# A change to a kernel

A Trainium2 kernel in raw Bass. Each change is traced through the code before it is run; then its result is given, and at the end why.

## The inputs

From the reference program:

~~~python
D_MODEL = 1024
BATCH = 1
SEQ = 512
DEPTH = 1
F32 = jnp.float32
EPS = 1e-6
MEM_LEN = 256
GRID_W = 64
CONV_W = 3
ML_HEADS = 4
ML_HEAD_DIM = 128
ML_WIDTH = ML_HEADS * ML_HEAD_DIM
ML_CHUNK = 64
NA_HEADS = 8
NA_HEAD_DIM = 64
NA_WIDTH = NA_HEADS * NA_HEAD_DIM
NA_WIN_ROWS_MAX = 8
NA_WIN_COLS = 16
XA_HEADS = 4
XA_HEAD_DIM = 128
XA_WIDTH = XA_HEADS * XA_HEAD_DIM
N_BRANCHES = 3
D_FF = 2816
IN_SPLITS = (ML_WIDTH, ML_WIDTH, ML_WIDTH, ML_WIDTH, 4 * ML_HEADS, 3 * NA_WIDTH, XA_WIDTH, N_BRANCHES * D_MODEL)
IN_WIDTH = sum(IN_SPLITS)
NEG_INIT = -1e30
DEPTH_2 = 2
N_A = DEPTH_2 // 2
N_B = DEPTH_2 - N_A
N_HEADS = 16
HEAD_DIM = D_MODEL // N_HEADS
Q_BLOCK = 128
_drawn_inputs = setup_inputs
def setup_inputs(seed=0):
    out = dict(first_inputs(seed))
    for name, value in second_inputs(seed + 1).items():
        if name != "x":
            out[name + "_2"] = value
    return out
def setup_inputs(seed=0):
    import zlib
    import numpy as np
    out = dict(_drawn_inputs(seed))
    spreads = {}
    factors = {'b_ml_igate': 8.0,
     'b_ml_conv': 7.156,
     'ml_norm_g': 2.826,
     'na_rpb': 5.397,
     'mem_norm_g': 8.0,
     'b_merge_gate': 8.0,
     'b_ffn_conv': 4.186,
     'attn_norm_2': 3.394,
     'ffn_norm_2': 5.395,
     'kv_norm_2': 28.728,
     'k_norm_2': 32.707,
     'q_norm_2': 27.253}
    for name, (base, spread) in spreads.items():
        noise = np.random.default_rng([zlib.crc32(name.encode()), seed]).standard_normal(out[name].shape)
        drawn = base * np.exp(spread * noise) if base else spread * noise
        out[name] = __import__('jax').numpy.asarray(drawn.astype(out[name].dtype))
    for name, factor in factors.items():
        out[name] = (out[name] * factor).astype(out[name].dtype)
    return out
~~~

## The kernel

This version passes the check below. Parts that the changes do not touch are left out, as marked.

~~~python
import numpy as np
import concourse.bass as bass
from concourse import mybir
F32 = mybir.dt.float32
F32R = mybir.dt.float32r
ALU = mybir.AluOpType
ACT = mybir.ActivationFunctionType
AX = mybir.AxisListType
P = 128
D = 1024
KB = D // P
S = 512
# ... lines 13 to 22 left out
ML_H, XA_H, FA_PAIRS, NA_PAIRS = 4, 4, 8, 4
# ... lines 24 to 38 left out
SLOTS = []
for _un in ("naq", "nak", "nav", "xq"):
    SLOTS.append(((_un, 0), None))
_na = [[("naq", _p + 1), ("nak", _p + 1), ("nav", _p + 1), (("xq", 1), ("memk", 0), ("memk", 2))[_p]] for _p in range(3)]
_na.append([("memv", 0), ("gate", 0), ("memv", 2), ("xq", 2)])
for _p, _units in enumerate(_na):
    for _s, _un in enumerate(_units):
        SLOTS.append((_un, ("na", _p, _s)))
        if _un[0] in ("memk", "memv"):
            SLOTS.append(((_un[0], _un[1] + 1), None))
for _j, _un in enumerate((("xq", 3), ("mlq", 0), ("mlk", 0), ("mlv", 0), ("mlo", 0), ("mlq", 1), ("mlk", 1),
                          ("mlv", 1))):
    SLOTS.append((_un, ("xa", _j // 4, _j % 4)))
for _j, _un in enumerate((("mlo", 1), ("mg", 0), ("mg", 1), ("mg", 2))):
    SLOTS.append((_un, ("ml", 0, _j)))
for _h in range(2):
    for _s, _un in enumerate(("mlq", "mlk", "mlv", "mlo")):
        SLOTS.append(((_un, _h + 2), ("ml", _h + 1, _s)))
for _j in range(6):
    SLOTS.append((("mg", _j + 3), ("ml", 3, _j) if _j < 4 else ("end", 4, _j - 4)))
# ... lines 59 to 69 left out
UNITS = [u for u, _ in SLOTS if u is not None]
UIDX = {u: n for n, u in enumerate(UNITS)}
NATT = len(UNITS)
BIAS_AFTER = {("xq", 0): 0, ("nav", 1): 1, ("naq", 3): 2, ("memk", 2): 3}
BIAS_UNITS = {UIDX[_u] + _v: (_p, _v) for _u, _p in BIAS_AFTER.items() for _v in range(3)}
FIRST_COLS = 2 * KB
START_ORDER = ([(0, "h", (0, 1)), (0, "w", (0, 1)), (0, "h", (2,)), (0, "l", (0,)), (0, "h", (3,)), (0, "w", (2, 3)),
                (0, "l", (1,)), (1, "h", (0, 1, 2, 3)), (1, "l", (0, 1))]
               + [_e for _k in (4, 5) for _e in
                  ((0, "l", (_k - 2,)), (1, "l", (_k - 2,)), (0, "h", (_k,)), (0, "w", (_k,)), (1, "h", (_k,)))]
# ... lines 80 to 85 left out
STEPS = [s for _, s in SLOTS if s is not None and s[0] in ("xa", "na")]
# ... lines 87 to 98 left out
GATE_T = [_un for _un, _ in SLOTS].index(("gate", 0))
_prev = None
for _t, (_un, _st) in enumerate(SLOTS):
    _ex = [("ht", _st[1] - 1)] if 2 in finishing(_st) else []
    if _prev is not None and _prev[0] in ("memv", "nav", "mlv"):
# ... lines 104 to 126 left out
                                         else ("k", "q", "ks", "g", "qs"))} for p in range(FA_PAIRS)}
FA_UNITS = [("q", "g", "k") if p == FA_LAST else ("k", "q", "g") for p in range(FA_PAIRS)]
FA_SLOTS = 3 * FA_PAIRS
FA_PARTS = (((3, 0),), ((2, 0),), ((1, 0), (0, 2 * P)))
FA_N = (4 * P, 3 * P, 3 * P)
# ... lines 132 to 137 stand in the diff
for _n, _nu, _no in (("bout", 8, 8), ("up2", 44, 44), ("down2", 24, 8)):
    U[_n], O[_n] = _u, _o
    _u, _o = _u + _nu, _o + _no
NUNITS = _u
HALF = ("mlq", "mlk", "mlo", "mg")
SPL = {"x": 0, "mem": 8, "out": 16, "down0": 24, "aout": 32, "down1": 40, "bout": 48}
NORM = {"x": 0, "mem": 1, "out": 2, "down0": 3, "aout": 4, "down1": 5, "bout": 6}
def two_blocks(nc, A, out):
    line = 512
    top = [(nc.sbuf_base + 63) // 64 * 64]
    def fixed(name, shape, dt=F32):
        t = nc.alloc_sbuf_tensor_at(name, shape, dt, offset=top[0])
# ... lines 150 to 152 left out
        top[0] += (n + 31) // 32 * 32
# ... lines 154 to 157 left out
    MX = fixed("MX", [P, 4])
    NX = fixed("NX", [P, 4])
    RS = fixed("RS", [P, 4])
    RI = fixed("RI", [P, 4])
    ND = fixed("ND", [P, 2 * TB])
# ... lines 163 to 168 stand in the diff
    RAW = fixed("RAW", [P, NSLOT, UW])
    WH = fixed("WH", [P, NSLOT, UW], F32R)
    WL = fixed("WL", [P, NSLOT, UW], F32R)
    R = fixed("R", [P, S])
    RM = fixed("RM", [P, M])
    SS = fixed("SS", [P, S])
    at_sq = top[0]
    SQ = fixed("SQ", [P, S])
    at_ta = top[0]
    TA = fixed("TA", [P, S])
    TC = fixed("TC", [P, S])
    TD = fixed("TD", [P, S])
    at_te = top[0]
    TE = fixed("TE", [P, S])
    SQL = nc.alloc_sbuf_tensor_at("SQL", [P, S], F32R, offset=at_ta)
    SSH = nc.alloc_sbuf_tensor_at("SSH", [P, S], F32R, offset=at_sq)
    SSL = nc.alloc_sbuf_tensor_at("SSL", [P, S], F32R, offset=at_te)
# ... lines 186 to 193 left out
    zone = (top[0] + line - 1) // line * line
    assert zone + 91 * 1024 <= nc.sbuf_usable_end, (zone, nc.sbuf_usable_end)
    def at(name, kib, shape, dt=F32):
        n = 4
        for d in shape[1:]:
            n *= d
        assert kib * 1024 + n <= 91 * 1024
        return nc.alloc_sbuf_tensor_at(name, shape, dt, offset=zone + int(kib * 1024))
    Y = at("Y", 0, [P, 12, S])
    MEMT = at("MEMT", 0, [P, KB, M])
    SX = at("SX", 24, [P, 2, S])
    PT = at("PT", 28, [P, 2, S])
# ... lines 206 to 213 stand in the diff
    XQ = at("XQ", 70, [P, 4, S])
    MK = at("MK", 78, [P, 4, M])
    MV = at("MV", 82, [P, MB, 4 * P])
    GT = at("GT", 0, [64, 4, S])
    UE = at("UE", 54, [P, ML_H, 2, S])
# ... lines 219 to 249 left out
    bank = [nc.alloc_psum_tensor(f"bank{b}", [P, S], F32) for b in range(8)]
    LB = bank[0:2]
    SB = bank[2:4]
# ... lines 253 to 257 left out
    sem = nc.alloc_semaphore
    raw_full = [sem(f"raw_full{s}") for s in range(NSLOT)]
    hi_ready, lo_ready, unit_done = sem("hi_ready"), sem("lo_ready"), sem("unit_done")
    lin_free = sem("lin_free")
    first_lo = [sem("first_lo0"), sem("first_lo1")]
    par_ready = sem("par_ready")
    steady = sem("steady")
    par_rest = sem("par_rest")
    x_in, par_in, mem_in, consts, masks = [sem(f"x_in{h}") for h in range(4)], sem("par_in"), [sem(f"mem_in{h}") for h in range(2)], sem("consts"), sem("masks")
    sq_ready, split_ready, parted = sem("sq_ready"), sem("split_ready"), sem("parted")
    xh_ready, x_sum = sem("xh_ready"), sem("x_sum")
    fin_sum = sem("fin_sum")
    norm_sum, r_ready = sem("norm_sum"), sem("r_ready")
    epi_done, half_act, v_src, v_ready = sem("epi_done"), sem("half_act"), sem("v_src"), sem("v_ready")
    extra_full = sem("extra_full")
    vn_in = [sem("vn_in0"), sem("vn_in1")]
    s_full, s_read, mx_ready, p_exp, p_ready = (sem(n) for n in ("s_full", "s_read", "mx_ready", "p_exp", "p_ready"))
    t_full, t_out, pv_done, o_free = sem("t_full"), sem("t_out"), sem("pv_done"), sem("o_free")
    bias_in = [sem("bias_in0"), sem("bias_in1")]
    bias_ready = sem("bias_ready")
# ... lines 278 to 283 stand in the diff
    conv_ready, glu_ready, ff_ready, ffh_ready, ffl_ready = (
        sem(n) for n in ("conv_ready", "glu_ready", "ff_ready", "ffh_ready", "ffl_ready"))
    a_ready, ah_ready, al_ready = sem("a_ready"), sem("ah_ready"), sem("al_ready")
    fgate_dve, fgate_act, fc_out = sem("fgate_dve"), sem("fgate_act"), sem("fc_out")
    cb_in = [sem("cb_in0"), sem("cb_in1")]
    q_raw, q_sq, q_lo, q_sum, q_rs, fg_ready = (
        sem(n) for n in ("q_raw", "q_sq", "q_lo", "q_sum", "q_rs", "fg_ready"))
    col_sum, v_full, f_v, f_g, f_epi = (sem(n) for n in ("col_sum", "v_full", "f_v", "f_g", "f_epi"))
    fs_full, fs_read, fp_exp, fp_ready, ft_full, ft_out, fpv, fo_free, fy = (
        sem(n) for n in ("fs_full", "fs_read", "fp_exp", "fp_ready", "ft_full", "ft_out", "fpv", "fo_free",
                         "fy"))
    f_mask = sem("f_mask")
    oh_ready, ol_ready, bout_read = sem("oh_ready"), sem("ol_ready"), sem("bout_read")
    out_done = sem("out_done")
    def col(name, n=0, rows=slice(0, P)):
        return PAR[rows, bass.ds(COL[name] + n, 1)]
    def turn_of(g, j):
        return slice(2 * (g % 2) + j, 2 * (g % 2) + j + 1)
# ... lines 302 to 330 left out
    def _(sp):
        def load(u0, j, i, per, src, width):
            s = (u0 + j) % NSLOT
            if u0 + j >= NSLOT:
                sp.wait_ge(lo_ready, i * per + (u0 + j - NSLOT + 1))
            sp.dma_start(RAW[:, s, 0:width], src).then_inc(raw_full[s], 16)
        def stream(name, w, iters, per):
            with sp.Fori(0, iters) as i:
                for j in range(per):
                    load(U[name], j, i, per, w[bass.ds(i * per + j, 1), :, :].rearrange("o p n -> p (o n)"), UW)
        def stream_down(name, w):
            with sp.Fori(0, 2) as i:
# ... lines 343 to 347 left out
        def load_x(n):
            sp.dma_start(X[:, 2 * n:2 * n + 2, :], A["x"][:, 2 * n:2 * n + 2, :]).then_inc(x_in[n], 16)
        for u in range(NATT):
            load(0, u, 0, 0, A["w_att"][u, :, :], UW)
            if u < 2:
                load_x(2 * u)
                load_x(2 * u + 1)
            if u == 3:
                sp.dma_start(PAR[:, FIRST_COLS:NCOL], A["par"][:, FIRST_COLS:NCOL]).then_inc(par_rest, 16)
            if UNITS[u] in BIAS_AFTER:
                p = BIAS_AFTER[UNITS[u]]
                if p >= 2:
                    sp.wait_ge(s_read, 2 * (SIDX[("na", p - 2, 3)] + 1))
                for j in range(2):
                    sp.dma_start(BN[p % 2][j][:, :, :], A["rpb"][p, :, j, :, :]).then_inc(bias_in[p % 2], 16)
            if u == 3:
                for h in range(2):
                    b = slice(h * KB // 2, (h + 1) * KB // 2)
                    sp.dma_start(MEMT[:, b, :], A["mem"][:, b, :]).then_inc(mem_in[h], 16)
            heads = {("mlk", 1): (0, 1), ("mg", 0): (2, 3)}.get(UNITS[u], ())
            if heads:
                if heads[0] == 0:
                    sp.wait_ge(gates_out, 16)
                    sp.wait_ge(o_free, NA_PAIRS)
                for h in heads:
                    for d in range(2):
                        row = gates_d[0, 32 * d + h, :]
                        sp.dma_start(UE[:, h, d, :], row.partition_broadcast(P)).then_inc(ue_in, 16)
        for j, (kind, n, b) in enumerate(MRG):
# ... lines 377 to 382 stand in the diff
        stream("ain", A["w_ain"], 6, 4)
        stream("aout", A["w_aout"], 2, 4)
        stream("up1", A["w_up1"], 11, 4)
        stream_down("down1", A["w_down1"])
        load(U["f"], 0, 0, 0, A["w_f"], UW)
        for n in range(2 * 4):
            load(U["fv"], n, 0, 0, A["w_fv"][n, :, :], UW)
        def row_biases(pp):
            if pp == 0:
                sp.wait_ge(fc_out, 16)
            if pp >= 2:
                sp.wait_ge(fs_read, 2 * FA_G * (pp - 1))
            for h in range(2):
                sp.dma_start(CB[:, pp % 2, h, :], fc_d[2 * pp + h, :].partition_broadcast(P))\
# ... lines 397 to 407 left out
        for n in range(KB):
            sp.wait_ge(lin_free, O["down2"] + n + 3)
            sp.dma_start(out[n, :, :], X[:, n, :]).then_inc(out_done, 16)
        sp.wait_ge(out_done, 16 * KB)
    @block.gpsimd
    def _(pool):
        def lo(u0, j, i, per):
# ... lines 415 to 417 left out
            for c in range(parts):
                w = slice(c * UW // LO_PARTS, (c + 1) * UW // LO_PARTS)
                last = nc.gpsimd.tensor_tensor(WL[:, s, w], RAW[:, s, w], WH[:, s, w].bitcast(F32), ALU.subtract)
# ... lines 421 to 423 left out
        def lo_forget():
# ... lines 425 to 427 left out
            nc.gpsimd.tensor_tensor(w[:, :, 32:48], raw[:, :, 0:16], w[:, :, 0:16].bitcast(F32), ALU.subtract)\
# ... lines 429 to 433 left out
        for t, v in ((TA[:, 0:P], 1.0), (TA[:, P:2 * P], 0.0), (IDN[:], 0.0), (LO[:], 1.0), (UP[:], 1.0), (EPSC[:], EPS), (ZERO[:], 0.0)):
            nc.gpsimd.memset(t, v).then_inc(consts, 1)
        pool.wait_ge(consts, 7)
        nc.gpsimd.tensor_copy(ONER[:], TA[:, 0:P])
        nc.gpsimd.memset(EPSC[:, 1:2], EPS * EPS)
        nc.gpsimd.memset(TA[0:64, P:P + 64], 1.0)
        pool.drain()
        nc.gpsimd.memset(TA[64:128, P + 64:2 * P], 1.0)
        pool.drain()
        nc.gpsimd.tensor_copy(BLK[:], TA[:, P:2 * P])
# ... lines 444 to 450 left out
        for u in range(NATT):
            lo(0, u, 0, 0)
            if u in BIAS_UNITS:
# ... lines 454 to 458 left out
                            "p (c r) -> p c r", r=ROWS)
                        nc.gpsimd.affine_select(
                            out=r, in_=r, compare_op=ALU.is_ge, fill=NEG, base=base + step * ROWS * first,
                            pattern=[[step * ROWS, count], [0, ROWS]], channel_multiplier=-step)
                select(0, 8 if v == 0 else 16, ROWS * (8 - 8 * v) + ROWS - 1, 1)
# ... lines 464 to 469 stand in the diff
                    .then_inc(yl_ready, 1)
        for j in range(len(MRG)):
            lo(U["merge"], j, 0, 0)
        los("out", 2, 4)
        los("up0", 11, 4)
# ... lines 475 to 483 left out
        def f_masks(pp, g):
# ... lines 485 to 489 left out
            b = slice((3 - g) * P, (4 - g) * P)
# ... lines 491 to 497 left out
        def lo_parted(n):
            s = (U["bout"] + n) % NSLOT
            pool.wait_ge(hi_ready, U["bout"] + n + 1)
            for w in [slice(c * 2 * P, min((c + 1) * 2 * P, KEND)) for c in range(LO_PARTS)]:
                nc.gpsimd.tensor_tensor(WL[:, s, w], RAW[:, s, w], WH[:, s, w].bitcast(F32), ALU.subtract)
            nc.gpsimd.tensor_tensor(WEL[:, n, :], RAW[:, s, KEND:UW], WEH[:, n, :].bitcast(F32), ALU.subtract)\
# ... lines 504 to 514 left out
    def _(act):
        A_ = nc.scalar.activation
        def hi(u0, j, i, per):
            if not isinstance(i, int) or u0 + j + i * per < NUNITS:
# ... lines 519 to 522 left out
                w = slice(0, width(u0 + j))
                A_(WH[:, s, w], RAW[:, s, w], ACT.Copy).then_inc(hi_ready, 1)
# ... lines 525 to 542 left out
        def x_hi(n):
            if n % 2 == 0:
                act.wait_ge(x_in[n // 2], 16)
            A_(XH[:, n, :], X[:, n, :], ACT.Identity, scale=col("mix_g", n)).then_inc(xh_ready, 1)
        def x_square(n):
            if n >= 2:
                act.wait_ge(x_sum, n - 1)
            A_(SB[n % 2][:], X[:, n, :], ACT.Square).then_inc(sq_ready, 1)
# ... lines 551 to 564 left out
        for t, (un, st) in enumerate(SLOTS):
            u = UIDX[un] if un else None
# ... lines 567 to 581 left out
            m = 0 if st == LAST_STEP else 4 * st[1] + st[2] + 1 if st and st[0] == "ml" else 4 * ML_H
            if m < 4 * ML_H:
# ... lines 584 to 592 left out
                for d in range(2):
                    w = slice(P * s, S) if d == 0 else slice(0, P * (s + 1))
                    A_(SXM[m % 2][:, d, w], UE[:, h, d, w], ACT.Relu, bias=UT[:, s, 32 * d + h:32 * d + h + 1])
                act.drain()
                for d in range(2):
                    w = slice(P * s, S) if d == 0 else slice(0, P * (s + 1))
# ... lines 599 to 604 left out
            for ts in lagging(st, 1):
                g = SIDX[ts]
                for j in range(2):
# ... lines 608 to 610 left out
                    A_(half_of(PT, g, j), TRB[j][:, 0:M], ACT.Copy).then_inc(t_out, 1)
            for n in MEM_SPLIT.get(t, ()):
                mem_split(n)
            for n in YH_SLOT.get(st, ()):
                if n < 8:
                    if n == 0:
                        act.wait_ge(mpv_done, 4 * (ML_H - 1))
                    if n == 7:
                        act.wait_ge(y_done, ML_H - 1)
                    A_(YH[n][:], Y[:, n, :], ACT.Copy).then_inc(yh_ready, 1)
                else:
                    if n == 8:
                        act.wait_ge(mpv_done, 4 * ML_H)
                    A_(YH[n][:], Y[:, n, :], ACT.Identity, scale=col("mlg", n - 8)).then_inc(yh_ready, 1)
            if 1 in finishing(st):
# ... lines 626 to 629 left out
                    A_(SQ[:, q * P:(q + 1) * P], HQ[:, q, :], ACT.Square, accum_out=HS[:, q:q + 1])
                act.drain()
                A_(HS[:], HS[:], ACT.Ln, scale=1.0 / P, bias=EPSC[:, 0:1])
                act.drain()
                A_(HS[:], HS[:], ACT.Exp, scale=-0.5)
                act.drain()
# ... lines 636 to 641 stand in the diff
                if un[0] == "mlo":
                    A_(SO[:, un[1] % 2, :], TA[:], ACT.Tanh, scale=0.5).then_inc(y_arg, 1)
                elif un[0] == "mg":
                    q = un[1]
                    c = (2 - q % 3) * KB + q // 3
                    A_(EG[q][:], TA[:], ACT.Tanh, scale=0.5, bias=HB[:, c:c + 1])\
                        .then_inc(y_arg, 1)
                else:
                    A_(TA[:], TC[:], ACT.Tanh, scale=0.5).then_inc(y_arg, 1)
# ... lines 651 to 667 left out
        act.wait_ge(y_done, ML_H)
        A_(YH[11][:], Y[:, 11, :], ACT.Identity, scale=col("mlg", 3)).then_inc(yh_ready, 1)
        done = 0
        for j, (kind, n, b) in enumerate(MRG):
            hi(U["merge"], j + AHEAD, 0, 0)
            if kind == "mg":
# ... lines 674 to 676 left out
                A_(EG[(3 * n + b) % EARLY][:], TA[:], ACT.Tanh, scale=0.5, bias=HB[:, c:c + 1]).then_inc(mg_act, 1)
            elif b == 2:
                act.wait_ge(mrg, n + 1)
                A_(GH[n][:], TA[:], ACT.Copy).then_inc(mrg_hi, 1)
# ... lines 681 to 719 left out
        def up(name, l, iters, fn):
            with act.Fori(0, iters) as i:
                for n in range(2):
                    hi(U[name], 2 * n + AHEAD, i, 4)
                    act.wait_ge(conv_ready, i * 2 + (FB * l + n + 1))
                    A_(TD[:], TC[:], fn).then_inc(glu_ready, 1)
                    hi(U[name], 2 * n + 1 + AHEAD, i, 4)
                    act.wait_ge(ff_ready, i * 2 + (FB * l + n + 1))
                    A_(blk(FH, i * 2 + n), TA[:], ACT.Copy).then_inc(ffh_ready, 1)
# ... lines 729 to 731 left out
        with act.Fori(0, 2) as i:
            for n in range(4):
# ... lines 734 to 736 left out
                A_(blk(AH, i * 4 + n), TA[:], ACT.Copy).then_inc(ah_ready, 1)
# ... lines 738 to 754 left out
        def o_split(n):
# ... lines 756 to 758 left out
            A_(AH[:, n, :], FY[:, n, :], ACT.Copy).then_inc(oh_ready, 1)
        def hi_parted(n):
# ... lines 761 to 766 left out
            A_(WEH[:, n, :], RAW[:, s, KEND:UW], ACT.Copy).then_inc(hi_ready, 1)
        def hi_behind(n):
# ... lines 769 to 771 left out
            A_(WH[:, s, :], RAW[:, s, :], ACT.Copy).then_inc(hi_ready, 1)
# ... lines 773 to 801 left out
        def turned(pp, g):
            c = FA_G * pp + g
            for j in range(2):
# ... lines 805 to 807 left out
                A_(FP[:, j, 0:FA_N[g]], TRB[j][:, 0:FA_N[g]], ACT.Copy).then_inc(ft_out, 1)
# ... lines 809 to 875 left out
    def _(dve):
        v = nc.vector
        def split(src, n, name, g, h, l, width=S, acc=SS):
            c = SPL[name] + n
            dve.wait_ge(sq_ready, c + 1)
            v.tensor_tensor(acc[:, 0:width], acc[:, 0:width], (SQ, TE)[c % 2][:, 0:width], ALU.add)
            v.scalar_tensor_tensor(out=l, in0=src, scalar=g, in1=h.bitcast(F32), op0=ALU.mult,
                                   op1=ALU.subtract).then_inc(split_ready, 1)
# ... lines 884 to 889 left out
        def x_lo(n):
            dve.wait_ge(xh_ready, n + 1)
            v.scalar_tensor_tensor(out=XL[:, n, :], in0=X[:, n, :], scalar=col("mix_g", n),
                                   in1=XH[:, n, :].bitcast(F32), op0=ALU.mult, op1=ALU.subtract)\
                .then_inc(split_ready, 1)
        def x_add(n):
            dve.wait_ge(sq_ready, n + 1)
            v.tensor_tensor(SS[:], SS[:], SB[n % 2][:], ALU.add).then_inc(x_sum, 1)
# ... lines 898 to 907 left out
        mlg = PAR[:, COL["mlg"]:COL["mlg"] + ML_H]
# ... lines 909 to 927 left out
        def conv3(c, taps, n, bias, off):
            mid = 0 - off
            w = [col(x, n) for x in taps]
            if bias is not None:
                v.tensor_scalar(TC[:], c[:], w[mid], col(bias, n), ALU.mult, ALU.add)
            else:
                v.tensor_scalar(TC[:], c[:], w[mid], None, ALU.mult)
            last = None
            for k in range(3):
# ... lines 937 to 940 left out
                if d < 0:
                    last = v.scalar_tensor_tensor(out=TC[:, -d:S], in0=c[:, 0:S + d], scalar=w[k],
                                                  in1=TC[:, -d:S], op0=ALU.mult, op1=ALU.add)
                else:
                    last = v.scalar_tensor_tensor(out=TC[:, 0:S - d], in0=c[:, d:S], scalar=w[k],
                                                  in1=TC[:, 0:S - d], op0=ALU.mult, op1=ALU.add)
# ... lines 947 to 954 stand in the diff
                den = HBANK[n][:, :, P]
                thr = THR[:, 0:3, 32 * n + h] if n < 2 else THR[:, 3, h:64:32]
                v.scalar_tensor_tensor(out=ND[:, sl], in0=den, scalar=-1.0, in1=thr, op0=ALU.mult, op1=ALU.max)
            dve.drain()
            for n, sl in ((0, slice(0, 3)), (1, slice(3, 6)), (2, slice(6, 8))):
# ... lines 960 to 968 left out
            for q in range(TB):
                b, n = h_place(1, q)
                c = h_den(1, q)
                last = v.scalar_tensor_tensor(out=HQ[:, q, :], in0=HBANK[b][:, n, 0:P], scalar=ND[:, c:c + 1],
                                              in1=HQ[:, q, :], op0=ALU.mult, op1=ALU.add)
            last.then_inc(nd_free, 1)
            dve.drain().then_inc(h_ready, 1)
        def y_lo(n):
            dve.wait_ge(yh_ready, n + 1)
            v.scalar_tensor_tensor(out=YL[n][:], in0=Y[:, n, :], scalar=col("mlg", n - 8),
                                   in1=YH[n][:].bitcast(F32), op0=ALU.mult, op1=ALU.subtract).then_inc(mrg_lo, 1)
        def branch(gates, b, bank_):
            v.scalar_tensor_tensor(out=gates[b], in0=gates[b], scalar=1.0, in1=bank_[:], op0=ALU.add, op1=ALU.mult)\
                .then_inc(lin_free, 1)
            dve.drain()
            if b == 1:
                v.tensor_tensor(gates[0], gates[0], gates[1], ALU.add)
# ... lines 986 to 989 left out
        for t, (un, st) in enumerate(SLOTS):
# ... lines 991 to 993 left out
            if st and st[0] in ("xa", "na"):
# ... lines 995 to 997 left out
                for j in range(2):
# ... lines 999 to 1005 left out
                    v.tensor_tensor_reduce(out=half_of(SX, g, j), in0=SB[j][:, 0:M], in1=b, scale=1.0, scalar=NEG,
                                           op0=ALU.add, op1=ALU.max, accum_out=MX[:, turn_of(g, j)])\
# ... lines 1008 to 1012 left out
            if t and SLOTS[t - 1][1] == LAST_STEP:
                done = [LAST_STEP]
            if st and st[0] in ("xa", "na") and t and SLOTS[t - 1][0] in LATE_KEYS:
                half_done(*SLOTS[t - 1][0], halfs)
# ... lines 1017 to 1034 left out
            if st and st[0] == "ml":
                dve.wait_ge(e_ready, m + 1)
                dve.wait_ge(ms_full, m + 1)
# ... lines 1038 to 1041 left out
                b = SB[m % 2]
# ... lines 1043 to 1048 left out
                dg = slice(P * s, P * (s + 1))
# ... lines 1050 to 1056 left out
            if t == GATE_T + 1:
# ... lines 1058 to 1061 left out
                v.tensor_copy(GT[:, 2, :], TA[64:128, :]).then_inc(gate_dve, 1)
# ... lines 1063 to 1070 left out
            if t == GATE_T + 4:
# ... lines 1072 to 1077 left out
                v.tensor_tensor(GU[:, 1, :], GT[:, 2, :], GU[:, 0, :], ALU.add).then_inc(gate_dve, 1)
                dve.drain().then_inc(v_src, 1)
            if un:
                kind, n = un
                dve.wait_ge(unit_done, UIDX[un] + 1)
# ... lines 1083 to 1100 left out
                elif kind in ("mlq", "mlk"):
# ... lines 1102 to 1104 left out
                    conv3(TA, ("mlc0", "mlc1", "mlc2"), c, "mlb", -1).then_inc(half_act, 1)
# ... lines 1106 to 1118 left out
            for e in EXTRA[t]:
# ... lines 1120 to 1122 left out
                if e[0] == "ht":
                    v.scalar_tensor_tensor(out=Y[:, 8 + e[1], :], in0=SO[:, e[1] % 2, :], scalar=1.0, in1=b[:],
                                           op0=ALU.add, op1=ALU.mult).then_inc(lin_free, 1)
# ... lines 1126 to 1147 left out
        for j, (kind, n, b) in enumerate(MRG):
# ... lines 1149 to 1151 left out
            if kind == "mg":
                done += 1
                v.tensor_tensor(TA[:], bank_[:], R[:], ALU.mult).then_inc(lin_free, 1)
# ... lines 1155 to 1158 left out
            if b == 2:
                v.tensor_tensor(gates[0], gates[0], gates[2], ALU.add)
                dve.drain()
                v.tensor_scalar(TA[:], gates[0], 0.5, None, ALU.mult).then_inc(mrg, 1)
                dve.wait_ge(mrg_hi, n + 1)
                v.tensor_tensor(GL[n][:], TA[:], GH[n][:].bitcast(F32), ALU.subtract).then_inc(mrg_lo, 1)
                dve.drain()
        def residual(name, iters, per, outs, gain, last=False, unrolled=None, banks=None):
            v.memset(SS[:], 0.0)
            if name == "down0":
                v.memset(TC[:], 0.0)
            dve.drain()
            def body(i):
                for n in range(outs):
# ... lines 1173 to 1177 left out
                    v.tensor_tensor(blk(X, nn), blk(X, nn), b[:], ALU.add).then_inc(lin_free, 1)
                    if not last:
                        dve.drain()
                        dve.wait_ge(sq_ready, i * outs + (SPL[name] + n + 1))
                        v.tensor_tensor(SS[:], SS[:], SQ[:], ALU.add)
                        if name == "down0":
                            v.tensor_tensor(TC[:], TC[:], TE[:], ALU.add)
                        v.scalar_tensor_tensor(out=blk(XL, nn), in0=blk(X, nn), scalar=col(gain, nn),
                                               in1=blk(XH, nn).bitcast(F32), op0=ALU.mult, op1=ALU.subtract)\
# ... lines 1187 to 1193 left out
            if not last:
                if name != "down0":
# ... lines 1196 to 1198 left out
                    v.tensor_tensor(SSL[:], SS[:], SSH[:].bitcast(F32), ALU.subtract).then_inc(parted, 1)
                dve.wait_ge(r_ready, NORM[name] + 1)
        def up(name, l, iters, off, taps, bias):
            with dve.Fori(0, iters) as i:
                for n in range(2):
                    nn = i * 2 + n
                    dve.wait_ge(unit_done, i * 4 + (U[name] + 2 * n + 1))
                    v.tensor_tensor(TA[:], LB[0 if (O[name] % 2) == 0 else 1][:], R[:], ALU.mult)\
                        .then_inc(lin_free, 1)
                    dve.drain()
                    conv3(TA, taps, nn, bias, off).then_inc(conv_ready, 1)
                    dve.wait_ge(unit_done, i * 4 + (U[name] + 2 * n + 2))
                    v.tensor_tensor(TE[:], LB[1 if (O[name] % 2) == 0 else 0][:], R[:], ALU.mult)\
                        .then_inc(lin_free, 1)
                    dve.drain()
                    dve.wait_ge(glu_ready, i * 2 + (FB * l + n + 1))
                    v.tensor_tensor(TA[:], TE[:], TD[:], ALU.mult).then_inc(ff_ready, 1)
# ... lines 1216 to 1221 stand in the diff
        with dve.Fori(0, 2) as i:
            for n in range(4):
                for r, dst in enumerate((TE, TD, TA)):
                    j = 3 * n + r
                    dve.wait_ge(unit_done, i * 12 + (U["ain"] + j + 1))
                    v.tensor_tensor(dst[:], LB[(O["ain"] + j) % 2][:], SS[:], ALU.mult).then_inc(lin_free, 1)
                dve.drain()
                v.tensor_tensor(TA[:], TA[:], TD[:], ALU.mult)
                dve.drain()
                conv3(TA, ("ac0", "ac1", "ac2"), i * 4 + n, None, -2)
                dve.drain()
                v.tensor_tensor(TA[:], TC[:], TE[:], ALU.mult).then_inc(a_ready, 1)
# ... lines 1234 to 1236 left out
                v.tensor_tensor(blk(AL, i * 4 + n), TA[:], blk(AH, i * 4 + n).bitcast(F32), ALU.subtract)\
# ... lines 1238 to 1241 left out
        def other_split(n):
            dve.wait_ge(ah_ready, KB + n + 1)
            v.scalar_tensor_tensor(out=AL[:, n, :], in0=X[:, n, :], scalar=col("ag1", n),
                                   in1=AH[:, n, :].bitcast(F32), op0=ALU.mult, op1=ALU.subtract)\
# ... lines 1246 to 1256 left out
        v.tensor_tensor(FC[:, 1, :], FC[:, 1, :], FC[:, 2, :], ALU.add)
        other_split(KB - 1)
        dve.drain()
        v.tensor_scalar(FC[:, 1, :], FC[:, 1, :], col("bf", 0, slice(0, 16)), None, ALU.add)
# ... lines 1261 to 1263 left out
        def o_split(n):
            dve.wait_ge(oh_ready, n + 1)
            v.tensor_tensor(AL[:, n, :], FY[:, n, :], AH[:, n, :].bitcast(F32), ALU.subtract).then_inc(ol_ready, 1)
# ... lines 1267 to 1277 left out
        def squares_lo(p, s):
            dve.wait_ge(q_sq, 2 * p + s + 1)
            v.tensor_tensor(SQL[:], SQ[:], SQH[:].bitcast(F32), ALU.subtract).then_inc(q_lo, 1)
        def head_sums(p, s):
            dve.wait_ge(q_rs, 2 * p + s + 1)
            n = f_name(p, s)
            v.scalar_tensor_tensor(out=SS[:], in0=f_bank(p, n + "s")[:], scalar=64 * EPS, in1=TD[:],
                                   op0=ALU.add, op1=ALU.mult).then_inc(lin_free, 1)
# ... lines 1286 to 1288 left out
        def head_done(p, s):
# ... lines 1290 to 1293 left out
            v.scalar_tensor_tensor(out=head, in0=SS[:], scalar=1.5, in1=head, op0=ALU.add, op1=ALU.mult)\
                .then_inc(f_epi, 1)
        def mins(pp, g):
            c = FA_G * pp + g
            dve.wait_ge(f_mask, c + 1)
            for j in range(2):
# ... lines 1300 to 1302 left out
                for n, (t, o) in enumerate(FA_PARTS[g]):
                    w = slice(o, o + P * (t + 1))
                    bias = CB[:, pp % 2, j, 0:P * (t + 1)] if t else CD[:, pp % 2, j, :]
                    last = v.tensor_tensor_reduce(out=FX[:, j, w], in0=SB[j][:, w], in1=bias, scale=1.0, scalar=-NEG,
                                                  op0=ALU.add, op1=ALU.min,
                                                  accum_out=NX[:, 2 * j + n:2 * j + n + 1])
                last.then_inc(fs_read, 1)
        def shares(pp, g):
            c = FA_G * pp + g
            for j in range(2):
                dve.wait_ge(fp_exp, 2 * c + j + 1)
                a = slice(2 * j, 2 * j + len(FA_PARTS[g]))
# ... lines 1315 to 1380 left out
    def _(pe):
        mm = nc.tensor.matmul
# ... lines 1383 to 1399 left out
        def norm(name, src, width, total):
# ... lines 1401 to 1406 left out
            if name == "down0":
                mm(bank[6][:], ONES[:], TC[:], start=True, stop=True).then_inc(fin_sum, 1)
            if name in ("x", "mem", "down0"):
                mm(NB[:, 0:width], ONES[:], src, start=True, stop=True).then_inc(norm_sum, 1)
            else:
                pe.wait_ge(parted, NORM[name] - (1 if name == "out" else 2))
                mm(NB[:], ONER[:], SSH[:], start=True, stop=False)
                mm(NB[:], ONER[:], SSL[:], start=False, stop=True).then_inc(norm_sum, 1)
# ... lines 1415 to 1419 left out
        def need(un):
            pe.wait_ge(epi_done, UIDX[un] + 1)
        extras = 0
        def products(st):
            kind, p, s = st
            g = SIDX[st]
            for j in range(2):
# ... lines 1427 to 1434 left out
                for k in range(MB):
# ... lines 1436 to 1441 left out
                    last = mm(dst, w, half_of(PT, g, j)[:, k * P:(k + 1) * P], start=k == 0, stop=k == MB - 1)
                last.then_inc(pv_done, 1)
        def turn_extra(e):
# ... lines 1445 to 1459 left out
            else:
                pe.wait_ge(v_src, VSRC[e[1:]] + 1)
                for k in range(MB if e[1] == "memv" else TB):
                    last = nc.tensor.transpose(LB[o % 2][:, P * k:P * (k + 1)], TC[:, P * k:P * (k + 1)], IDN[:])
# ... lines 1464 to 1475 left out
        def ml_products(h, s):
# ... lines 1477 to 1485 left out
            for d in range(2):
                for q in range(s, TB) if d == 0 else range(s + 1):
# ... lines 1488 to 1490 left out
                    last = mm(HBANK[b][:, n, :], (PT, PB)[d][:, m % 2, P * q:P * (q + 1)], V[:, h % 2, s, :],
                              start=first, stop=final)
            last.then_inc(mpv_done, 1)
        for t, (un, st) in enumerate(SLOTS):
            before = SLOTS[t - 1][1] if t else None
            if st and st[0] in ("xa", "na"):
                kind, p, s = st
                g = SIDX[st]
                if s == 0:
                    need(("xq", 2 * p + 1) if kind == "xa" else ("nak", p))
                for j in range(2):
                    if g >= 1:
                        pe.wait_ge(s_read, 2 * g + j - 1)
                    if kind == "xa":
                        h = 2 * p + j
                        mm(SB[j][:, 0:M], XQ[:, h, P * s:P * (s + 1)], MK[:, h, :], start=True, stop=True)\
                            .then_inc(s_full, 1)
                    else:
                        r = slice(64 * j, 64 * j + 64)
                        mm(SB[j][:, 0:M], QN[r, p % 2, P * s:P * (s + 1)], KN[r, p % 2, KEY0[s]:KEY0[s] + M],
                           start=True, stop=True)\
                            .then_inc(s_full, 1)
            if st and st[0] == "ml":
# ... lines 1514 to 1526 stand in the diff
            if before == LAST_STEP:
                for ts in STEPS[-2:]:
                    products(ts)
            if before and before[0] == "ml":
                ml_products(before[1], before[2])
            if un:
# ... lines 1533 to 1537 left out
                if t == 0:
                    for n, (tt, part, ks) in enumerate(START_ORDER):
                        bb = mixer_bank(LEV[SLOTS[tt][0]])
                        if part == "h":
                            pe.wait_ge(hi_ready, tt + 1)
                        for k in ks:
                            w = slice(k * P, (k + 1) * P)
                            ends = n == START_LAST[tt] and k == KB - 1
                            if part == "h":
                                pe.wait_ge(xh_ready, k + 1)
                                last = mm(bb[:], WH[:, tt, w], XH[:, k, :], start=k == 0, stop=False)
                            elif part == "l":
                                pe.wait_ge(split_ready, k + 1)
                                last = mm(bb[:], WH[:, tt, w], XL[:, k, :], start=False, stop=ends)
                            else:
# ... lines 1553 to 1556 left out
                                last = mm(bb[:], WL[:, tt, w], XH[:, k, :], start=False, stop=ends)
# ... lines 1558 to 1563 left out
                elif t < 5:
                    b = mixer_bank(o)
                    pe.wait_ge(hi_ready, t + 1)
                    for k in range(KB):
                        w = slice(k * P, (k + 1) * P)
                        mm(b[:], WH[:, t % NSLOT, w], XH[:, k, :], start=k == 0, stop=False)
                        mm(b[:], WH[:, t % NSLOT, w], XL[:, k, :], start=False, stop=False)
                    pe.wait_ge(lo_ready, t + 1)
                    for k in range(KB):
                        last = mm(b[:], WL[:, t % NSLOT, k * P:(k + 1) * P], XH[:, k, :], start=False, stop=k == KB - 1)
                    last.then_inc(unit_done, 1)
                elif un[0] in ("memk", "memv"):
                    unit(0, UIDX[un], 0, 0, KB, MH, ML, 0, LB[o % 2], width=M)
                else:
                    unit(0, UIDX[un], 0, 0, KB, XH, XL, 0, mixer_bank(o))
# ... lines 1579 to 1583 left out
        for j, (kind, n, b) in enumerate(MRG):
# ... lines 1585 to 1590 left out
        def linear(name, iters, per, xh, xl, ready, norm_of=None, halfway=None, two=0):
            def part(j, k0, k1):
# ... lines 1593 to 1597 left out
                for k in range(k0, k1):
                    pe.wait_ge(ready[0], ready[1] + k + 1)
                    w = slice(k * P, (k + 1) * P)
                    a, b = (xh[k][:], xl[k][:]) if isinstance(xh, list) else (xh[:, k, :], xl[:, k, :])
                    mm(bank_[:], WH[:, s, w], a, start=k == 0, stop=False)
                    mm(bank_[:], WH[:, s, w], b, start=False, stop=False)
                    last = mm(bank_[:], WL[:, s, w], a, start=False, stop=k == KB - 1)
# ... lines 1605 to 1722 left out
        def f_sums(p, s):
# ... lines 1724 to 1728 left out
            mm(f_bank(p, use)[:], BLK[:], SQL[:], start=False, stop=True).then_inc(q_sum, 1)
# ... lines 1730 to 1744 left out
        def bout_ends():
# ... lines 1746 to 1751 left out
            for n in range(NSLOT):
                mm(BOUT[n][:], WEH[:, n, :], AL[:, k, :], start=False, stop=True).then_inc(unit_done, 1)
# ... lines 1754 to 1827 left out
    of = {"memk": kv[0:4], "memv": kv[4:8], "xq": xq, "naq": na[0], "nak": na[1], "nav": na[2],
          "gate": _units(wg), "mlq": ml[0], "mlk": ml[1], "mlv": ml[2], "mlo": ml[3]}
# ... lines 1830 to 1886 left out
~~~

## The check

Each version is built for the chip and then run in the instruction-level simulator with its race detector on. The run must end, and the outputs must be finite and agree with the reference within bounds. A version can fail by a data race, a semaphore race, a deadlock, NaN or inf, wrong values, a read of memory that it has not written, or a refusal by the build. The simulator fills memory that was never written with NaN and refuses most reads of bytes that still belong to an earlier tile. The race detector takes semaphore waits and drains, with what follows from them, as order. Queue order serves between TensorE's matmuls and transposes, except in the row-tile case below; on another engine it does not order a compute instruction's write after an earlier compute instruction's read, whatever the distance. It also counts as data races, when nothing orders them, two engines on one PSUM bank and 32-partition quadrant, reads included; two matmuls from different row tiles of one tiling mode into one bank and quadrant; and two Pool instructions in which different Q7 cores both read or both write the same 16 partitions, the cores being counted from each operand's start partition. A wait on an engine's compute instruction covers its earlier compute instructions. Most reads of SBUF or PSUM bytes last written under another tensor's name are refused, padding included.

## Change 1, to the kernel above

~~~diff
--- before.py
+++ after.py
@@ -132,6 +132,7 @@
 FA_G = len(FA_PARTS)
 FA_STEPS = FA_G * FA_PAIRS
 LATE_KEYS = (("mlk", 1), ("mlk", 2), ("mlk", 3))
+QK_AFTER = {UIDX[(_k, _h)] + 4: (_k, _h) for _h in range(ML_H) for _k in ("mlq", "mlk")}
 def fa_step(n):
     return n - 4 if 4 <= n < FA_STEPS + 4 else None
 _o = O["fa"] + FA_L * FA_PAIRS
@@ -163,6 +164,7 @@
     HS = fixed("HS", [P, TB])
     RC = fixed("RC", [P, 2 * TB])
     top[0] = (top[0] + line - 1) // line * line
+    at_x = top[0]
     X = fixed("X", [P, KB, S])
     XH = fixed("XH", [P, KB, S], F32R)
     XL = fixed("XL", [P, KB, S], F32R)
@@ -206,8 +208,11 @@
     PB = at("PB", 32, [P, 2, S])
     ZERO = at("ZERO", 22, [P, M])
     GU = at("GU", 32, [64, 2, S])
-    Q = at("Q", 36, [P, 2, S])
-    K = at("K", 40, [P, 2, S])
+    Q = at("Q", 36, [P, 2, S], F32R)
+    K = at("K", 40, [P, 2, S], F32R)
+    QK = nc.alloc_sbuf_tensor_at("QK", [P, S], F32, offset=at_x)
+    QL = [nc.alloc_sbuf_tensor_at(f"QL{n}", [P, S], F32R, offset=at_x + 4 * S * (1 + n)) for n in range(2)]
+    KL = [nc.alloc_sbuf_tensor_at(f"KL{n}", [P, S], F32R, offset=at_x + 4 * S * (3 + n)) for n in range(2)]
     SO = at("SO", 44, [P, 2, S])
     V = at("V", 48, [P, 2, TB, P + 1])
     THR = at("THR", 53, [P, TB, 64])
@@ -278,6 +283,7 @@
     gate_dve, gate_act, gates_out, ue_in = sem("gate_dve"), sem("gate_act"), sem("gates_out"), sem("ue_in")
     e_ready, ms_full, ms_read, mp_ready, mpv_done, nd_free = (
         sem(n) for n in ("e_ready", "ms_full", "ms_read", "mp_ready", "mpv_done", "nd_free"))
+    qk_raw, qk_high, qk_low = sem("qk_raw"), sem("qk_high"), sem("qk_low")
     h_ready, h_rs, y_arg, y_done = (sem(n) for n in ("h_ready", "h_rs", "y_arg", "y_done"))
     yh_ready, yl_ready = sem("yh_ready"), sem("yl_ready")
     mg_arg, mg_act, mrg, mrg_hi, mrg_lo = (sem(n) for n in ("mg_arg", "mg_act", "mrg", "mrg_hi", "mrg_lo"))
@@ -377,6 +383,10 @@
             wd = UW if kind == "mg" else UW // 2
             c0 = b * UW if kind == "mg" else 3 * UW + b * wd
             load(U["merge"], j, 0, 0, A["w_mrg"][n, :, c0:c0 + wd], wd)
+            if j == 0:
+                sp.wait_ge(ms_full, 4 * ML_H)
+                for n in range(KB // 2):
+                    load_x(n)
         stream("out", A["w_out"], 2, 4)
         stream("up0", A["w_up0"], 11, 4)
         stream_down("down0", A["w_down0"])
@@ -464,6 +474,12 @@
                 first = 24 if v == 2 else 16
                 select(first, KC - first, ROWS * (7 + 8 * v), -1)
                 pool.drain().then_inc(bias_ready, 1)
+            if u in QK_AFTER:
+                kind, h = QK_AFTER[u]
+                hi_, lo_ = (Q, QL) if kind == "mlq" else (K, KL)
+                pool.wait_ge(qk_high, 2 * h + (1 if kind == "mlq" else 2))
+                nc.gpsimd.tensor_tensor(lo_[h % 2][:], QK[:], hi_[:, h % 2, :].bitcast(F32), ALU.subtract)\
+                    .then_inc(qk_low, 1)
             for n in YL_AFTER.get(UNITS[u], ()):
                 pool.wait_ge(yh_ready, n + 1)
                 nc.gpsimd.tensor_tensor(YL[n][:], Y[:, n, :], YH[n][:].bitcast(F32), ALU.subtract)\
@@ -636,6 +652,10 @@
                 for q in range(TB):
                     last = A_(HQ[:, q, :], HQ[:, q, :], ACT.Copy, scale=HS[:, q:q + 1])
                 last.then_inc(h_rs, 1)
+            before = SLOTS[t - 1][0] if t else None
+            if before and before[0] in ("mlq", "mlk"):
+                act.wait_ge(qk_raw, 2 * before[1] + (1 if before[0] == "mlq" else 2))
+                A_((Q if before[0] == "mlq" else K)[:, before[1] % 2, :], QK[:], ACT.Copy).then_inc(qk_high, 1)
             if un and un[0] in HALF:
                 k = sum(1 for x in UNITS[:u] if x[0] in HALF)
                 act.wait_ge(half_act, k + 1)
@@ -947,8 +967,11 @@
             return last
         def half_done(kind, n, count):
             dve.wait_ge(y_arg, count)
-            v.scalar_tensor_tensor(out=(Q if kind == "mlq" else K)[:, n % 2, :], in0=TA[:], scalar=1.0,
-                                   in1=TC[:], op0=ALU.add, op1=ALU.mult)
+            earlier = 2 * n + (0 if kind == "mlq" else 1)
+            if earlier:
+                dve.wait_ge(qk_low, earlier)
+            v.scalar_tensor_tensor(out=QK[:], in0=TA[:], scalar=1.0, in1=TC[:], op0=ALU.add, op1=ALU.mult)\
+                .then_inc(qk_raw, 1)
         def head_out(h):
             dve.wait_ge(mpv_done, 4 * h + 4)
             for n, sl in ((0, slice(0, 3)), (1, slice(3, 6)), (2, slice(6, 8))):
@@ -1216,6 +1239,8 @@
                     dve.wait_ge(ffh_ready, i * 2 + (FB * l + n + 1))
                     v.tensor_tensor(blk(FL, nn), TA[:], blk(FH, nn).bitcast(F32), ALU.subtract).then_inc(ffl_ready, 1)
                     dve.drain()
+        for n in range(KB // 2):
+            dve.wait_ge(x_in[n], 32)
         residual("out", 2, 4, 4, "fg0")
         up("up0", 0, 11, -1, ("fc00", "fc01", "fc02"), "fb0")
         residual("down0", 2, 12, 4, "ag0")
@@ -1514,13 +1539,15 @@
                 _, h, s = st
                 m = 4 * h + s
                 if s == 0:
-                    need(("mlk", h))
+                    pe.wait_ge(qk_low, 2 * h + 2)
                 if m == 0:
                     pe.wait_ge(s_read, 2 * len(STEPS))
                 if m >= 2:
                     pe.wait_ge(ms_read, m - 1)
-                mm(SB[m % 2][:], K[:, h % 2, P * s:P * (s + 1)], Q[:, h % 2, :], start=True, stop=True)\
-                    .then_inc(ms_full, 1)
+                keys = slice(P * s, P * (s + 1))
+                mm(SB[m % 2][:], K[:, h % 2, keys], Q[:, h % 2, :], start=True, stop=False)
+                mm(SB[m % 2][:], K[:, h % 2, keys], QL[h % 2][:], start=False, stop=False)
+                mm(SB[m % 2][:], KL[h % 2][:, keys], Q[:, h % 2, :], start=False, stop=True).then_inc(ms_full, 1)
             for ts in lagging(st, 2):
                 if ts not in STEPS[-2:]:
                     products(ts)
~~~

### Trace

1. Hunks in order.
 - `QK_AFTER`: maps unit index + 4 to (kind, head).
 - `at_x`: names X's offset.
 - Q and K become F32R; QK, QL[0..1] and KL[0..1] are laid on X blocks 0, 1-2 and 3-4.
 - Semaphores `qk_raw`, `qk_high`, `qk_low`.
 - SP reloads X after merge load 0, behind `ms_full` 16.
 - Pool subtracts to form the low parts.
 - ACT copies QK into Q/K one slot later.
 - `half_done` writes QK behind `qk_low`.
 - DVE waits `x_in[n]` 32 before `residual("out")`.
 - PE replaces `need(("mlk", h))` by `qk_low`, and one matmul by three.

2. Addresses. 4*S is 2048 bytes, one X block. QK takes block 0, QL blocks 1 and 2, KL blocks 3 and 4, all inside X's 8 blocks. No space is added, and Q and K keep their size.

3. Number units from mlq0 = a: mlk0 a+1, mlv0 a+2, mlo0 a+3, mlq1 a+4, mlk1 a+5, mlv1 a+6, mlo1 a+7, mg0..2 a+8..10, mlq2 a+11, mlk2 a+12, mlv2 a+13, mlo2 a+14, mlq3 a+15, mlk3 a+16, mlv3 a+17, mlo3 a+18, mg3..8 a+19..24. Pool entries fall at a+4, a+5, a+8, a+9, a+15, a+16, a+19, a+20. The order is mlq0, mlk0, mlq1, mlk1 and so on, so `qk_low` rises in the order of the waits 2h+1, 2h+2. All keys are distinct and below NATT.

4. Does QK get overwritten while still read? `half_done` waits `earlier` = 2n or 2n+1. For mlk0 that is `qk_low` 1. Pool reached it after `qk_high` 1, which is ACT's read of QK. Both readers are therefore finished. For mlk3 the wait is 7, the same chain. Only the first write has no such wait, and nothing read QK before it.

5. The first write to X's bytes. X's earlier readers are `x_hi` and `x_square` on ACT and `x_lo` on DVE. DVE's `x_add` waits `sq_ready`, covering ACT's reads once all 8 are counted, `x_hi` being ordered through `xh_ready`. DVE's own `x_lo` reads carry `split_ready`, which PE waits on before the unit_done that DVE waits on later. Pool's QL/KL writes follow `qk_high`, which follows `qk_raw`. This closes.

6. Q[h % 2] reuse. ACT writes Q[0] for head 2 after `qk_raw` 5. The DVE op behind it is in or after slot ml(1,0), where `dve.wait_ge(ms_full, m + 1)` is 5. Head 0's matmuls are m = 0..3, so they are complete, and so are the reads of QL[0], since the increment sits on the third matmul. K[0] comes later still. Head 3 against head 1: slot ml(2,0) waits `ms_full` 9, covering m = 4..7. This also protects QL[1] and KL[1].

7. Are PE's operands ready? `pe.wait_ge(qk_low, 2 * h + 2)` at s = 0. Pool's op 2h+2 waited `qk_high` 2h+2, so ACT's Q and K writes and Pool's low parts are all covered. The removed `need` spoke only for the epilogues up to and including mlk's; V has its own path in the left-out product lines. Later tenants of Q's and K's bytes that are ordered after PE's matmuls are ordered after Pool's reads too.

8. Deadlock, first trip: DVE's `half_done("mlk",0)` waits `qk_low` 1, given after Pool's `lo(a+4)`. That needs the raw load, `hi_ready` a+5 and a free weight slot. NSLOT is left out, but loops that use `(u0 + j) % NSLOT` with per = 4 allow only divisors of 4, so at most 4, and unit a is complete by then. ACT issues the hi of a+4 at slot a+4-AHEAD. With AHEAD 2 or more, that is slot a+2 or earlier. ACT's wait for `qk_raw` 2 is in slot a+2, after the presumably early `hi` call. AHEAD = 1 would hang, and its value is left out.

9. Middle trips. `half_done("mlq",1)` at slot a+4 waits `qk_low` 2, from Pool at a+5; SP loads a+5 before its `gates_out`/`o_free` waits, which follow that load. `half_done("mlk",1)` is late, at slot a+6, waiting `qk_low` 3 from Pool at a+8, whose hi is at slot a+6 or before. PE at ml(1,0), slot a+11, needs 4, from Pool at a+9. PE at ml(2,0), slot a+15, needs 6, from Pool at a+16, whose hi is at slot a+14 or before and whose weight slot needs unit a+12.

10. Last trip. `half_done("mlk",3)` needs 7, from Pool at a+19, after unit a+15. PE at ml(3,0), slot a+19, needs 8, from Pool at a+20, after unit a+16. Could Pool be stuck in a YL wait before that? `YH` 0 needs `mpv_done` 12, which PE gives only in slot a+19, after this wait. A YL 0 placed at a unit before a+20 would close a cycle. `YL_AFTER` is left out; in unit a+20 itself the new block stands before the YL loop.

11. SP's stop at `ms_full` 16. Merge load 0 is already issued. PE's m = 15 needs unit a+21 (slot m = 14) and `ms_read` 14. ACT work up to slot a+21 asks for hi of a+21+AHEAD; with AHEAD 3 that is a+24, the last mixer unit. Merge load 1 is not needed before m = 15, so no cycle appears here.

12. Reloading X. `ms_full` 16 means all matmuls reading QL/KL are done; PE's wait on `qk_low` 8 covers Pool's and ACT's reads of QK. The four `load_x` calls rewrite all 8 blocks under the name X, so the name check is met. DVE waits each `x_in[n]` 32 before its first X read, and ACT in that phase follows DVE's adds. The first-round waits for 16 ended long before the second increments, ordered through `ms_full`.

13. Arithmetic and legality. The score becomes Kh·Qh + Kh·Ql + Kl·Qh, dropping only low times low. All operands are F32R, written as F32R by ACT or Pool. One group runs start, middle, stop in SB[m % 2], with `pe.wait_ge(ms_read, m - 1)` before it. Pool touches only SBUF. The dropped K·Q product was fp32 and the scale is unchanged.

14. ACT's new wait stands after the `finishing` work and before its own tanh. For mlk1, DVE's `half_done` follows the score reduces, which need only earlier ACT output. For mlk2 and mlk3 the call site is among left-out lines. ACT's wait in slot a+13 or a+17 hangs only if DVE needs later ACT work first; no printed line shows that.

15. Weighing. The reuse of X, the double buffers and the reload are each ordered by printed waits. The riskiest new access is DVE's overwrite of QK, closed by `dve.wait_ge(qk_low, earlier)`. The remaining risk is a cycle through unseen `AHEAD`, `YL_AFTER` or late-key placement; no such cycle follows from printed lines. The forecast is a pass, with deadlock the next likeliest.

Verdict before the run: it passes the check (chance of passing: 79 in 100).

### Result

The version passed the check. It also gave the right result on a Trainium2 chip.

## Why change 1 passed

A near version failed with a data race:

~~~text
RaceCondition: Single-core race (core 0)
WRITE(UE_104) without proper synchronization with prior op WRITE(QK_92) which is DVE instruction #270, but this WRITE is only synchronized with DVE instructions through #269. The current op is SDMA packets on HWDGE queue of SP (qSPDynamicHW) engines 0,1,2,3,4,5,6,7,8,9,10,11,12,13,14,15 (#49 on engine 0).
[cut]
~~~

From that version to this one:

~~~diff
--- before.py
+++ after.py
@@ -165,4 +165,5 @@
     RC = fixed("RC", [P, 2 * TB])
     top[0] = (top[0] + line - 1) // line * line
+    at_x = top[0]
     X = fixed("X", [P, KB, S])
     XH = fixed("XH", [P, KB, S], F32R)
@@ -210,7 +211,7 @@
     Q = at("Q", 36, [P, 2, S], F32R)
     K = at("K", 40, [P, 2, S], F32R)
-    QK = at("QK", 60, [P, S])
-    QL = [at(f"QL{n}", 62 + 4 * n, [P, S], F32R) for n in range(2)]
-    KL = [at(f"KL{n}", 64 + 4 * n, [P, S], F32R) for n in range(2)]
+    QK = nc.alloc_sbuf_tensor_at("QK", [P, S], F32, offset=at_x)
+    QL = [nc.alloc_sbuf_tensor_at(f"QL{n}", [P, S], F32R, offset=at_x + 4 * S * (1 + n)) for n in range(2)]
+    KL = [nc.alloc_sbuf_tensor_at(f"KL{n}", [P, S], F32R, offset=at_x + 4 * S * (3 + n)) for n in range(2)]
     SO = at("SO", 44, [P, 2, S])
     V = at("V", 48, [P, 2, TB, P + 1])
@@ -383,4 +384,8 @@
             c0 = b * UW if kind == "mg" else 3 * UW + b * wd
             load(U["merge"], j, 0, 0, A["w_mrg"][n, :, c0:c0 + wd], wd)
+            if j == 0:
+                sp.wait_ge(ms_full, 4 * ML_H)
+                for n in range(KB // 2):
+                    load_x(n)
         stream("out", A["w_out"], 2, 4)
         stream("up0", A["w_up0"], 11, 4)
@@ -1235,4 +1240,6 @@
                     v.tensor_tensor(blk(FL, nn), TA[:], blk(FH, nn).bitcast(F32), ALU.subtract).then_inc(ffl_ready, 1)
                     dve.drain()
+        for n in range(KB // 2):
+            dve.wait_ge(x_in[n], 32)
         residual("out", 2, 4, 4, "fg0")
         up("up0", 0, 11, -1, ("fc00", "fc01", "fc02"), "fb0")
~~~

The fragile point is where QK, QL and KL live. UE is `at("UE", 54, [P, ML_H, 2, S])`, 16 KiB per partition, so it covers 54 to 70 KiB. The near version put QK at 60 to 62, exactly `UE[:, 1, 1, :]`, and QL/KL at 62 to 70, the planes of heads 2 and 3. SP fills heads 0 and 1 after loading `("mlk", 1)`, waiting only for `gates_out` and `o_free`. Neither wait covers DVE's later QK writes. The message names that pair: the SP DMA writing UE against DVE #270 writing QK, with order only through #269. Which `half_done` #270 is, the message does not say. A wait alone would not have served, since QK is rewritten through head 3 while UE must stay live.

Here `offset=at_x` moves them to X blocks 0 to 4. X's startup readers are ordered before the first QK write. Its next printed use is the residual add, so the bytes are idle if restored. `sp.wait_ge(ms_full, 4 * ML_H)` holds the reload until the last score matmul, and `dve.wait_ge(x_in[n], 32)` holds `residual("out")` until it lands. Dropping either wait was not run. The deciding rule, from the code and message: tensors sharing bytes need disjoint, ordered lifetimes.

The trace in hindsight. Steps 5 and 12 decide it: X's startup readers precede the first QK write, and the reload is fenced on both sides. Recounted, `QK_AFTER` gives a+4, a+5, a+8, a+9, a+15, a+16, a+19, a+20, and the waits 1, 2, 3, 4, 6, 7, 8 match. Steps 8, 9 and 11 rested on guesses for `AHEAD` and `NSLOT`, step 10 on `YL_AFTER`, step 14 on the call site of `half_done`, and step 12 on ACT following DVE's adds. The pass in the simulator settles the doubts about a cycle there, and the separate chip run gave right values.

To carry over. When new buffers are laid over an old tensor, list every writer of those bytes, DMAs included, across the new lifetime; if the old contents are needed again, check that the reload waits for the last borrower and that the next reader waits for the reload's own count.
